# A change to a kernel

A Trainium2 kernel in Tile. Each change is traced through the code before it is run; then its result is given, and at the end why.

## The inputs

From the reference program:

~~~python
D_MODEL = 1024
BATCH = 1
SEQ = 1024
DEPTH = 1
RET_HEADS = 4
RET_DK = 256
RET_DV = 512
RET_CHUNK = 128
RET_QK_W = RET_HEADS * RET_DK
RET_V_W = RET_HEADS * RET_DV
ATT_GROUPS = ((128, 1), (512, 4), (2048, 16))
N_ATT_GROUPS = len(ATT_GROUPS)
ATT_HEADS_PER_GROUP = 4
ATT_HEAD_DIM = 128
ATT_GROUP_W = ATT_HEADS_PER_GROUP * ATT_HEAD_DIM
N_ATT_HEADS = N_ATT_GROUPS * ATT_HEADS_PER_GROUP
REL_BUCKETS = 32
REL_MAX_DIST = 2048
D_FF = 4 * D_MODEL
N_BRANCHES = 2
RMS_EPS = 1e-6
GN_EPS = 1e-5
ROPE_BASE = 10000.0
IN_SIZES = ([RET_QK_W, RET_QK_W, RET_V_W, RET_V_W]
            + [ATT_GROUP_W] * (3 * N_ATT_GROUPS)
            + [D_MODEL] * N_BRANCHES)
IN_COLS = sum(IN_SIZES)
IN_OFFSETS = [sum(IN_SIZES[:i + 1]) for i in range(len(IN_SIZES) - 1)]
kernel_name = "hybrid_retention_dilated_attn_block"
_drawn_inputs = setup_inputs
def setup_inputs(seed: int = 0) -> dict:
    key = jax.random.key(seed)
    ks = jax.random.split(key, 18)
    nrm = jax.random.normal
    f32 = jnp.float32
    return {
        "x": nrm(ks[0], (BATCH, SEQ, D_MODEL), f32),
        "c": nrm(ks[1], (BATCH, D_MODEL), f32),
        "w_ada": nrm(ks[2], (DEPTH, D_MODEL, 6 * D_MODEL), f32) * D_MODEL ** -0.5,
        "b_ada": nrm(ks[3], (DEPTH, 6 * D_MODEL), f32) * 0.02,
        "norm1_g": 1.0 + 0.02 * nrm(ks[4], (DEPTH, D_MODEL), f32),
        "w_in": nrm(ks[5], (DEPTH, D_MODEL, IN_COLS), f32) * D_MODEL ** -0.5,
        "rel_bias": nrm(ks[6], (REL_BUCKETS, N_ATT_HEADS), f32) * 0.5,
        "ret_gn_g": 1.0 + 0.02 * nrm(ks[7], (DEPTH, RET_V_W), f32),
        "ret_gn_b": 0.02 * nrm(ks[8], (DEPTH, RET_V_W), f32),
        "w_ret_out": nrm(ks[9], (DEPTH, RET_V_W, D_MODEL), f32) * RET_V_W ** -0.5,
        "w_att_out": nrm(ks[10], (DEPTH, ATT_GROUP_W, D_MODEL), f32) * ATT_GROUP_W ** -0.5,
        "w_o": nrm(ks[11], (DEPTH, D_MODEL, D_MODEL), f32) * D_MODEL ** -0.5,
        "norm2_g": 1.0 + 0.02 * nrm(ks[12], (DEPTH, D_MODEL), f32),
        "w_ff1": nrm(ks[13], (DEPTH, D_MODEL, D_FF), f32) * D_MODEL ** -0.5,
        "w_ff2": nrm(ks[14], (DEPTH, D_FF, D_MODEL), f32) * D_FF ** -0.5,
        "norm_f_g": 1.0 + 0.02 * nrm(ks[15], (D_MODEL,), f32),
    }
def setup_inputs(seed=0):
    import zlib
    import numpy as np
    out = dict(_drawn_inputs(seed))
    spreads = {}
    factors = {'norm1_g': 5.291,
     'ret_gn_g': 21.418,
     'ret_gn_b': 21.525,
     'norm2_g': 13.749,
     'norm_f_g': 21.063,
     'rel_bias': 14.762}
    for name, (base, spread) in spreads.items():
        noise = np.random.default_rng([zlib.crc32(name.encode()), seed]).standard_normal(out[name].shape)
        drawn = base * np.exp(spread * noise) if base else spread * noise
        out[name] = __import__('jax').numpy.asarray(drawn.astype(out[name].dtype))
    for name, factor in factors.items():
        out[name] = (out[name] * factor).astype(out[name].dtype)
    return out
~~~

## The kernel

This version passes the check below. Parts that the changes do not touch are left out, as marked.

~~~python
import itertools
import math
from contextlib import ExitStack
import numpy as np
import concourse.bass as bass
import concourse.tile as tile
from concourse import mybir
from concourse._compat import with_exitstack
F32 = mybir.dt.float32
F32R = mybir.dt.float32r
AF = mybir.ActivationFunctionType
ALU = mybir.AluOpType
# ... lines 13 to 111 left out
def block_kernel(ctx, tc, io, stop=None, dbg=None):
# ... lines 113 to 168 left out
    ORDER = ("11", "s1", "s3", "s2", "12", "22", "s4")
# ... lines 170 to 235 left out
        def run(self, items, sums, before=lambda q, n: None, after=lambda q, n: None, ahead=lambda q, n: False,
                rate=lambda q: 9, between=lambda q, n: None):
# ... lines 238 to 758 left out
    def u_place(i, part, j):
        name = f"uw{part}{i}{j}"
        return whl.tile([P, 1024], F32R, tag="w" + part, name=name) if i % 2 == 0 else x4(name, F32R)
    def u_block(i, blk, j):
        s, b = USEQ[i][0], ("11", "12", "21", "22").index(blk)
# ... lines 764 to 853 left out
    def more_values(ahead):
# ... lines 855 to 872 left out
        def pair_load(q):
            for part in (1, 2):
                a_load(q, part)
# ... lines 876 to 894 left out
        for i in range(len(USEQ)):
# ... lines 896 to 912 left out
            for p in range(4):
# ... lines 914 to 923 left out
                if i == last:
                    BA.prep((0, ORDER[p]))
# ... lines 926 to 956 left out
                t = x4(f"xa{name}{m}", F32R)
                XA[name, m] = t[:, :512], t[:, 512:]
            hi, lo = XA[name, m]
            nc.scalar.copy(hi, r)
            late_low(lambda lo=lo, r=r, hi=hi: nc.vector.tensor_sub(lo, r, fv(hi)))
    r_pairs = [("r", t, h) for h in range(H) for t in "qk"]
    a_pairs = [("a", g, p) for p in range(2) for g in range(3)]
    g_pairs = [("g", i) for i in range(len(GATES) // 2)]
    k_pairs = [("k", 2, p) for p in range(2)]
    s_pairs = [("s", i) for i in range(H * 3 // 4)]
    PAIRS = [{"r": r_pairs, "a": a_pairs, "g": g_pairs, "k": k_pairs, "s": s_pairs}[i].pop(0)
             for i in "rargrarkrargrarkgagasss"]
    MOD0 = 16 * len(ORDER) + 4
    NA = len(PAIRS)
    OA = {}
    def a_load(q, part):
        pair = PAIRS[q]
        src = io[{"g": "w_gate2", "a": "w_aq", "k": "w_ak2", "s": "w_rg2"}.get(pair[0]) or f"w_r{pair[1]}"]
        i = 2 * pair[1] + pair[2] if pair[0] == "a" else pair[-1]
        if q == 0 or q % 2 == 0 and part == 2:
            r = x4(f"wa{q}{part}")
        else:
            r = wraw.tile([P, 1024], F32, tag="raw", name=f"wa{q}{part}")
        nc.sync.dma_start(r, src[2 * i + part - 1])
        BA.raw[q, part] = r
    def a_place(kind, name):
        return x4(name, F32R) if kind == "x" else whl.tile([P, 1024], F32R, tag=kind, name=name)
    def a_two(name):
        t = x4(name)
        return t.rearrange("p (a b) -> p a b", a=2)
    pairs = {}
    def a_temps(name, i):
        if i == 0:
            pairs[name] = a_two(name)
        return pairs[name][:, i]
    def a_out(q, n, x, y=None):
        pair = PAIRS[q]
        if q not in OA:
            OA[q] = [x4(f"qa{q}{i}") for i in range(2)]
        i, t = int(n[0]) - 1, int(n[1]) - 1
        o, view = OA[q][i][:, 512 * t:512 * t + 512], lambda z: z
        if pair[0] in "ak" and pair[1] == 1:
            o = OA[q][i].rearrange("p (r n i) -> p r n i", r=4, n=2)[:, :, t, :]
            view = lambda z: z.rearrange("p (i r) -> p r i", r=4)
        elif pair[0] in "ak" and pair[1] == 2:
            o = OA[q][i].rearrange("p (r i) -> p r i", r=8)[:, :, 64 * t:64 * t + 64]
            view = lambda z: z.rearrange("p (i r) -> p r i", r=8)
        f = {"g": AF.Sigmoid, "s": AF.Silu}.get(pair[0], AF.Copy)
        if y is None:
            nc.scalar.activation(o, view(x), f)
        else:
            (nc.vector.tensor_add if n == "12" else nc.vector.tensor_sub)(o, view(x), view(y))
            if pair[0] in "gs":
                nc.scalar.activation(o, o, f)
        if n in ("12", "21"):
            if pair[0] == "g":
                dst = gate_d[GATES[2 * pair[1] + i]]
            elif pair[0] == "a":
                dst = aq_d[pair[2], pair[1], i]
            elif pair[0] == "k":
                dst = ak_d[pair[2], i]
            elif pair[0] == "s":
                dst = srg_d[2 * pair[1] + i]
            else:
                return
            nc.sync.dma_start(dst, OA[q][i])
    def rotate(q):
        _, t, h = PAIRS[q]
        u, v = BA.t[q]
        for hf in range(2):
            hs = slice(512 * hf, 512 * hf + 512)
            x1, x2, cos, sin = OA[q][0][:, hs], OA[q][1][:, hs], cs[:, 0, hs], cs[:, 1, hs]
            for f, o, x, y in ((nc.vector.tensor_mul, u, x2, sin), (nc.vector.tensor_mul, v, x1, sin),
                               (nc.vector.tensor_mul, x1, x1, cos), (nc.vector.tensor_mul, x2, x2, cos),
                               (nc.vector.tensor_sub, x1, x1, u), (nc.vector.tensor_add, x2, x2, v)):
                f(o, x, y)
                yield
        for i in range(2):
            nc.sync.dma_start(qk_d[h][:, 2 * (t == "k") + i], OA[q][i])
    gate_d = [dram.tile([P, S], F32, name=f"gated{i}") for i in range(16)]
# ... lines 1037 to 1044 stand in the diff
            t = cs[:, i % 2]
            if i > 1:
                m = G1 + i - 2
                nc.vector.scalar_tensor_tensor(t, t, 1.0, cb, op0=ALU.mult, op1=ALU.mult, accum_out=mods[:, m:m + 1])
            if i < NV:
                nc.sync.dma_start(t, io["w_ada"][G1 + i])
            if i == NV + 1:
                m = mods[:, G1:G1 + NV]
                nc.vector.tensor_add(m, m, vec[:, VC_BADA + G1:VC_BADA + G1 + NV])
    def queries_keys(ahead):
        for _ in range(4):
            copy_block()
        sums = [(q, n) for q in range(NA) for n in ORDER][4:]
        def before(q, n):
            if n == ORDER[0] and q + 2 < NA:
                for part in (1, 2):
                    a_load(q + 2, part)
        turns = []
        def after(q, n):
            if q == 0 and n == "22":
                gn_signs()
            if q == 3 and n == "22":
                nc.sync.dma_start(decay, io["decay"])
            if n in ("s1", "s2", "12"):
                copy_block()
            if turns:
                next(turns[0], None) or None
            if n == ORDER[-1] and PAIRS[q][0] == "r":
# ... lines 1073 to 1079 stand in the diff
            if q == NA - 1 and n == "12":
                v_base_load(0)
            if q == NA - 1 and n in ("12", "22"):
                v_w(0, int(n == "22"))
                v_low(0, int(n == "22"))
        BA.run([(q, n) for q in range(NA) for n in ORDER], sums, before, after, lambda q, n: n == "s2", lambda q: 1 if q == 0 else 2)
        while turns:
            drain(turns.pop())
        values(ahead)
    VPLAN = {"11": ("11", 1, "a"), "12": ("21", 1, "b"), "s1": ("t1", 1, "c"), "s2": ("t2", -1, "a"),
             "s3": ("t3", -1, "a"), "22": ("t4", -1, "a"), "s4": ("22", 1, "c")}
    VSEQ = [(hp, n) for hp in range(2) for n in VPLAN if n not in ("11", "12")]
    V = {"post": []}
    def v_place(i, part, j):
        name = f"vw{part}{i}{j}"
        return whl.tile([P, 1024], F32R, tag="w" + part, name=name) if i % 3 == 1 else x4(name, F32R)
    def v_load(i):
        hp, n = VSEQ[i]
        for j in range(2):
            lo = V["w", i, j] = v_place(i, "l", j)
            nc.sync.dma_start(fv(lo), wv_d[n][2 * hp + j])
    def v_w(i, j):
        lo, hi, sign = V["w", i, j], v_place(i, "h", j), float(VPLAN[VSEQ[i][1]][1])
        nc.scalar.activation(hi, fv(lo), AF.Copy, scale=sign)
        V["w", i, j] = hi, lo
        V["low", i, j] = lo, hi, sign
    def v_low(i, j):
        lo, hi, sign = V.pop(("low", i, j))
        if sign > 0:
            nc.vector.tensor_sub(lo, fv(lo), fv(hi))
        else:
            nc.vector.scalar_tensor_tensor(lo, fv(lo), -1.0, fv(hi), op0=ALU.mult, op1=ALU.subtract)
    def v_mm(i, p):
        hp, n = VSEQ[i]
        x, _, bank = VPLAN[n]
        new = n == "s1"
        if new:
            V["ps", bank, p] = ps_s(f"v{bank}{hp}{p}")
        for m in range(4):
            xh, xl = (t[:, p * P:p * P + P] for t in XA[x, m])
            wh, wl = (t[:, 512 * (m % 2):512 * (m % 2) + 512] for t in V["w", i, m // 2])
            mm3([V["ps", bank, p]], (xh, xl), [(wh, wl)], new and m == 0, m == 3, True)
    def v_post(i, p):
        hp, n = VSEQ[i]
        ps = V["ps", VPLAN[n][2], p]
        if n == "s1":
            V["r", p] = x4(f"vr{hp}{p}", F32R)
        r1, r2 = (fv(V["r", p])[:, 512 * j:512 * j + 512] for j in range(2))
        if n == "s2":
            nc.scalar.copy(r1, ps)
            return
        if n == "s1":
            nc.scalar.mul(r2, ps, -1.0)
            return
        t = V["r", p].rearrange("p (a b) -> p a b", a=2)
        if n != "s4" and i > len(VSEQ) - 4:
            t = x4(f"vo{i}{p}", F32R).rearrange("p (a b) -> p a b", a=2)
        elif n != "s4":
            t = wraw.tile([P, 2, DV], F32R, tag="raw", name=f"vo{i}{p}")
        if n == "22":
            nc.scalar.mul(t[:, 0], ps, -1.0)
            nc.vector.scalar_tensor_tensor(t[:, 1], ps, -1.0, fv(t[:, 0]), op0=ALU.mult, op1=ALU.subtract)
        else:
            src, dst = {"s3": (r2, r2), "s4": (r1, r2)}[n]
            (nc.vector.tensor_sub if n == "s3" else nc.vector.tensor_add)(dst, src, ps)
            nc.scalar.copy(t[:, 0], dst)
            nc.vector.tensor_sub(t[:, 1], dst, fv(t[:, 0]))
        blk = {"s4": "12", "s3": "22", "22": "21"}[n]
        nc.sync.dma_start(v_d[2 * hp + int(blk[0]) - 1][:, p + 4 * (int(blk[1]) - 1)], fv(t))
    def v_base(hp, p):
        V["ps", "a", p] = ps_s(f"va{hp}{p}")
        nc.scalar.copy(V["ps", "a", p], V["m", hp, p // 2][:, 512 * (p % 2):512 * (p % 2) + 512])
    def v_base_load(hp):
        for j in range(2):
            V["m", hp, j] = t = x4(f"vm{hp}{j}")
            nc.sync.dma_start(t.rearrange("p (a b) -> p a b", a=2), m11_d[hp][:, 2 * j:2 * j + 2])
    def values(ahead):
        last = len(VSEQ) - 1
        for i, (hp, n) in enumerate(VSEQ):
            if i + 2 <= last:
                v_load(i + 2)
            for p in range(4):
                v_mm(i, p)
                if V["post"]:
                    v_post(*V["post"].pop())
                V["post"].append((i, p))
                if i == 3 and p == 0:
                    v_base_load(1)
                if n == "s1" and p > 0:
                    v_base(hp, p - 1)
                if n == "s2" and p == 0:
                    v_base(hp, 3)
                if p < 2 and i < last:
                    v_w(i + 1, p)
                    if p:
                        v_low(i + 1, 0)
# ... lines 1176 to 1182 stand in the diff
                    first["release"]()
                if i == last - 1 and p in (1, 2):
                    jit_qk(p - 1)
                if i == last - 1 and p == 3:
                    ahead(2)
                if i == last and p == 0:
                    for m in range(4):
                        nc.gpsimd.dma_start(hh[2 * m][:, 512:], h12_d[m][:, 0])
                        nc.gpsimd.dma_start(hl[2 * m][:, 512:], h12_d[m][:, 1])
        v_post(*V["post"].pop())
        open_ret()
        chunk_tiles()
        for g in (1, 2):
            fetch(g)
        for i in range(2):
            R["s", i] = [R["p"].tile([P, 2, DV], F32R, name=f"state{n}{i}") for n in "hl"]
        R["state"] = R["p"].tile([P, 2, DV], F32, name="state")
        banks(False, True)
        hd["sT0"] = ps_s("sT00")
    steps.add(first_values, manual=True)
    steps.add(more_values, manual=True)
    steps.add(queries_keys, manual=True)
    RGW, n = [], 0
    for g in range(NG):
        RGW += [g - (g > 1)] * (n < 8 * len(RGW) + 1 <= n + RG[g // NC][g % NC])
        n += RG[g // NC][g % NC]
    for h in range(H):
        for c in range(NC):
            steps.add((lambda h, c: lambda ahead, *w: chunk(h, c, ahead, *w))(h, c),
                      ([wsplit(io["w_rg"][RGW.index(NC * h + c)])] if NC * h + c in RGW else []),
                      manual=True)
    A = {}
    att_ctx = ExitStack()
    right_ctx = ExitStack()
    def open_att():
        ret_ctx.close()
        r0.close()
        A["r1"] = right_ctx.enter_context(tc.tile_pool(name="right1", bufs=1, side="right", reuse_waits="tile"))
        A["p"] = att_ctx.enter_context(tc.tile_pool(name="att", bufs=1, reuse_waits="tile"))
    def ring(name, dt=F32R):
        return A["p"].tile([P, 1024], dt, tag="ring", bufs=8, name=name)
    GW = (1920, 1536, 1024)
    def pslice(g, t, blk):
        if g == 0:
            return (t[:, 0:128], 1) if blk == 0 else (t[:, 128 + 256 * (blk - 1):128 + 256 * blk], 2)
        if g == 1:
            r, n = blk // 2, blk % 2
            return (t[:, 384 * r:384 * r + 128], 1) if n == 0 else (t[:, 384 * r + 128:384 * r + 384], 2)
        return t[:, 128 * blk:128 * (blk + 1)], 1
    def tok(g, blk):
        return slice(128 * blk, 128 * blk + 128)
    def keys(g, blk):
        if g == 0 and blk > 0 or g == 1 and blk % 2 == 1:
            return slice(128 * (blk - 1), 128 * (blk + 1))
        return tok(g, blk)
    def by_blocks(ps, g):
        v = flat(ps)
        if g == 1:
            return v.rearrange("p (n i r) -> p r n i", n=2, r=4)
        if g == 2:
            return v.rearrange("p (i r) -> p r i", r=8)
        return v
    def shaped(t, g):
        if g == 1:
            return t.rearrange("p (r n i) -> p r n i", r=4, n=2)
        if g == 2:
            return t.rearrange("p (r i) -> p r i", r=8)
        return t
    SB = {
        0: [[1, 2], [3, 4], [5, 6], [7, 0]],
        1: [[1, 3], [5, 7], [0, 2, 4, 6]],
        2: [[0, 1, 2, 3], [4, 5, 6, 7]],
    }
    def bias_load(pair):
        bt = A["p"].tile([P, 1280], F32, tag="bias", name=f"bias{pair}")
        A["bias"] = bt
        for g in range(3):
            for a in range(2):
                src = bias_d[g][2 * pair + a]
                if g < 2:
# ... lines 1263 to 1717 left out
    def r_x_load(i):
        n, c = RSEQ[i]
        b = RPLAN[n][0]
        for m in range(4):
            h = 2 * c + m // 2
            src = y_d[h][:, YB.index(b)] if b in YB else yt_d[b][h]
# ... lines 1724 to 1752 left out
    def r_place(i, part, s):
        name = f"rw{part}{i}{s}"
        if i == 0:
            return G["p"].tile([P, 1024], F32R, tag="g0", bufs=8, name=name)
        if i % 3 == 1:
            return whl.tile([P, 1024], F32R, tag="w" + part, name=name)
# ... lines 1759 to 1938 left out
    def w1_load(q, part):
        if q < 2:
            t = G["p"].tile([P, 1024], F32, tag="g1", bufs=8, name=f"w1r{q}{part}")
        elif q < 3 or (q, part) == (3, 1):
            t = wraw.tile([P, 1024], F32, tag="raw", name=f"w1r{q}{part}")
        else:
            t = G["p"].tile([P, 1024], F32, tag="g0", bufs=8, name=f"w1r{q}{part}")
        nc.sync.dma_start(t, io["w_ff1"][2 * q + part - 1])
        BF.raw[q, part] = t
# ... lines 1948 to 1977 left out
    def a_sums(q, part):
        e, o = M["out", q]
        r = A["r1"].tile([P, 2, 512], F32, tag="att", bufs=8, name=f"as{q}{part}")
        if part == 0:
# ... lines 1982 to 1988 left out
        nc.sync.dma_start(xs_d[q // 4][:, 3 + 2 * part:5 + 2 * part, q % 4], r)
# ... lines 1990 to 2004 left out
    def ff1(ahead):
# ... lines 2006 to 2089 left out
        for q, part in ((3, 2), (4, 1), (4, 2)):
            w1_load(q, part)
# ... lines 2092 to 2096 left out
        sums += [(q, n) for q in range(4, NQ) for n in ORDER if (q, n) != (4, "11")]
        items = [(q, n) for n in ("s4", "22") for q in range(2)] + sums
        def before(q, n):
            if q > 2 and n == ("s1" if q < 5 else "11") and q + 2 < NQ:
                for part in (1, 2):
                    w1_load(q + 2, part)
# ... lines 2103 to 2107 left out
        late.update({(q + 1, n): (q, part) for q in range(4, 4 * NS) for part, n in enumerate(("11", "s1"))})
# ... lines 2109 to 2123 left out
        BF.run(items, sums[:], before, after, lambda q, n: n == "s2" or n == "22" and q < 2,
               lambda q: 2 if q > 3 and next(place) % len(ORDER) == 5 else 1, between)
# ... lines 2126 to 2140 left out
    def b_raw(c, b, s):
# ... lines 2142 to 2144 left out
        nc.sync.dma_start(t, io["w_ff2s"][(4 * c + ("11", "12", "21", "22").index(b)) * 2 + s])
# ... lines 2146 to 2469 left out
~~~

## The check

Each version is built for the chip and then run in the instruction-level simulator with its race detector on. The run must end, and the outputs must be finite and agree with the reference within bounds. A version can fail by a data race, a semaphore race, a deadlock, NaN or inf, wrong values, a read of memory that it has not written, or a refusal by the build. The simulator fills memory that was never written with NaN and refuses most reads of bytes that still belong to an earlier tile. Tile gives a tile its slot at its first write; tiles of one tag take their slots in the order in which the code first writes them, while other ready work may be reordered; a deadlock over slots is found when the kernel is built.

## Change 1, to the kernel above

~~~diff
--- before.py
+++ after.py
@@ -1037,8 +1037,8 @@
     BA = Blocks("qa", XA, ["x"] * 4 + ["wh", "wl"] * 3, lambda kind: True, a_place, a_two, a_temps, a_out)
     NV = 32
     turn = {"n": 0, "i": 0}
-    def mod_turn():
-        turn["n"] += 1
+    def mod_turn(part=1):
+        turn["n"] += part
         while turn["i"] < NV + 2 and 4 * turn["n"] > 7 * turn["i"]:
             i = turn["i"]
             turn["i"] += 1
@@ -1073,7 +1073,7 @@
                 while turns:
                     drain(turns.pop())
                 turns.append(rotate(q))
-            if q * len(ORDER) + ORDER.index(n) >= MOD0:
+            if q * len(ORDER) + ORDER.index(n) >= MOD0 and q < NA - 1:
                 mod_turn()
             if q == NA - 1 and n in ("s1", "s4"):
                 v_load(n == "s4")
@@ -1176,7 +1176,7 @@
                 if p == 2 and i < last:
                     v_low(i + 1, 1)
                 if i > 1:
-                    mod_turn()
+                    mod_turn(0.6)
                 if i == last - 2 and p == 2:
                     fetch(0)
                 if i == last - 2 and p == 3:
~~~

### Trace

1. Hunks in order.
 - Hunk 1: `mod_turn(part=1)` adds `part` to `turn["n"]`. The loop under it is unchanged; it touches `cs[:, i % 2]`, `mods`, and the DMA from `w_ada`.
 - Hunk 2: the call in `after` gains `and q < NA - 1`, so the last pair makes no turn.
 - Hunk 3: the call in `values` becomes `mod_turn(0.6)`.
 - No new tile, tag, PSUM bank, or operand shape appears; what moves is how many turns happen and when.

2. What one turn does. `while turn["i"] < NV + 2 and 4 * turn["n"] > 7 * turn["i"]` runs body i, with NV = 32, so i = 0..33.
 - i = 0, 1: only a DMA of `io["w_ada"][G1 + i]` into `cs[:, i % 2]`.
 - i = 2..31: the product with `cb` is reduced into `mods[:, G1 + i - 2]`, then the next load goes into the same half.
 - i = 32, 33: only the reductions into `mods[:, G1 + 30]` and `mods[:, G1 + 31]`.
 - i = 33 = NV + 1 also runs `nc.vector.tensor_add(m, m, vec[...])`, the bias add over all 32 columns.
 Body 33 needs 4n > 231, so n > 57.75.

3. Does the float part break an index? `turn["n"]` is only compared; `i` is taken from `turn["i"]`, which still grows by 1. Slices and column numbers remain integers. Closed by `turn["i"] += 1`.

4. Is it legal to load `cs` at the new times? `cs` is also the table read by `rotate(q)`. The string "rargrarkrargrarkgagasss" has 23 letters, so NA = 23, and its last r is at q = 14. Turns begin at index MOD0 = 16*7 + 4 = 116, q = 16, as before. Delaying later turns moves no load earlier than that. Inside the stream, body i reads half i % 2 before the same body reloads it; Tile tracks this pair and adds the waits. Closed by `t = cs[:, i % 2]` followed by the multiply and then the `dma_start`.

5. Count in `queries_keys`. Before: indices 116..160, 45 calls. After: q = 22 is excluded, whose indices are 154..160, so 116..153 remain: 38 calls, n = 38. This takes `after` as called once per item; the body of `run` is left out. At n = 38, 4n = 152 > 7*21 = 147 but not > 154, so bodies 0..21 have run. In the old code n = 45 gave 180 > 175, bodies 0..25.

6. Count in `values`. VPLAN has seven names, less "11" and "12", so five per hp and VSEQ has 10 entries; last = 9. The call stands inside `for p in range(4)` under `if i > 1`, so i = 2..9 gives 8*4 = 32 calls.
 - First call, i = 2, p = 0: n = 38.6, 154.4 > 154, body 22 runs.
 - Middle, after 16 calls (end of i = 5): n = 47.6, 190.4 > 189, body 27 has run; 196 is not passed.
 - Last, i = 9, p = 3: n = 38 + 19.2 = 57.2, 4n = 228.8. Body 32 needs more than 224 and runs; body 33 needs more than 231 and does not.
 Rounding of 0.6 is far too small to cover the missing 2.2.
 In the old code n reached 58 at the 13th call, i = 5, p = 0, and the total was 77, so body 33 ran with room to spare.

7. Is there a later drain? The printed code after the loop in `values` is `v_post`, `open_ret()`, `chunk_tiles()`, `fetch`, state tiles, `banks`, and the `ps_s` tile for `hd["sT0"]`; none calls `mod_turn`. The two changed calls are the only printed ones, and the old schedule completed inside `values`, so it needed no tail.

8. Consequence. `mods[:, G1 + 31]` is never given its reduction, and columns G1..G1+31 never receive `VC_BADA`. `w_ada` has 6*1024 output columns, 48 blocks of 128. Which layer reads each column, and whether `mods` is cleared at allocation, is in lines left out. Without a clear, the last column is bytes nothing has written, and the modulation that consumes it reads them, which here are NaN. With a clear, the result would be finite but wrong, and the missing bias alone, about 0.02 per entry, spoils the other 31 columns slightly.

9. Neighbours. The removed turns in the last pair carried no wait that `v_load`, `v_base_load`, `v_w` or `v_low` depends on; those use other tiles. No new queue cycle appears in the printed lines.

10. Weighing. The unfinished turn is certain on every schedule, being a count in Python. The effect that stops the run is likely the read of the unwritten column of `mods`; a run that ends with finite wrong values would come only if `mods` were cleared beforehand. The forecast is failure by a read of memory never written.

Verdict before the run: it reads memory that it has not written, or goes out of bounds (chance of passing: 4 in 100).

### Result

The version read memory that it had not written, or went out of bounds.

~~~text
RuntimeError: Attempt to read data for sbuf tensor mods_73 (id: 8) accessed memory that's partially uninitialized
~~~

## Trying a fix

Steps 6 and 8 found it: `mods_73` is `mods`, partially uninitialized because body 33 needs n above 57.75 and `mod_turn(0.6)` ends at 57.2. The repair can supply the missing turns in `values`; a larger part there keeps the last pair free of them.

~~~diff
--- before.py
+++ after.py
@@ -1177,5 +1177,5 @@
                     v_low(i + 1, 1)
                 if i > 1:
-                    mod_turn(0.6)
+                    mod_turn(0.875)
                 if i == last - 2 and p == 2:
                     fetch(0)
~~~

From 38, the 23rd call, at i = 7 and p = 2, gives n = 58.125 and 4n = 232.5, above 231, so body 33 and its bias add run before `first["release"]()`. The value 0.875 is exact in binary. No tile or slot is added. The remaining risk is a left-out reader of `mods` placed earlier, or fewer calls of `after` than counted; all 32 calls reach 66, which leaves a margin of about eight turns. Chance of passing: 90 in 100.

The patched version passed the check.

The pass confirms that body 33 now runs in time for its readers; the patched version was not run on a chip. The patch cures the fault: the missing reduction and bias add are issued. It gives up part of the spreading, since the turns end at the 23rd of 32 calls. Another place to mend is after the loop in `values`, where the remaining bodies could be drained, provided that no left-out line before that point reads these columns of `mods`; that was not run.

## Why change 1 failed

With no drain afterwards, the share per call is free only as long as the sum over the calls ahead of the first reader of these columns passes the threshold of the last body in `mod_turn`, the one under `if i == NV + 1`. Before the change each call counted a whole turn and the last pair took part, so the work ended well inside `values`.

A chip would be harmed too (not run): the column would hold whatever SBUF held before, and all 32 columns would lack `VC_BADA`.

The trace in hindsight. The forecast was right, and step 6 decided it. The recount agrees with steps 2, 4, 5 and 6. Step 5 rested on the left-out body of `run` for one `after` per item. Steps 7 and 8 left open whether a left-out line drains the turns or clears `mods`. The message settles the second: nothing had filled all the bytes that were read. The patched version, which differs only in the share per call, fits the count of 38 but does not prove it, since its margin of about eight turns would cover a somewhat smaller one.

To carry over. When calls that advance a paced piece of work are removed or given a smaller share, sum the shares over every remaining call ahead of the first reader of the result, count any drain there as well, and compare the total with the threshold of the last body, because that body may hold the final write and the closing step.
